# Second layer norm: division of the mean subtraction between the vector engine and Pool

A Trainium2 kernel in raw Bass, reviewed for correctness before it was run.

## The reference

~~~python
import math
import jax, jax.numpy as jnp
from jax import lax
import numpy as np
D_MODEL = 1024
BATCH = 1
SEQ = 256
DEPTH = 2
DEC_BATCH = 8
DEC_SEQ = 1
PAST_LEN = 2048
PAGE_SIZE = 128
MIX_WIDTH = D_MODEL
HG_WIDTH = 3 * D_MODEL // 8
HG_DK = 64
HG_DV = 64
HG_HEADS = HG_WIDTH // HG_DV
RET_WIDTH = 3 * D_MODEL // 8
RET_DV = 64
RET_HEADS = RET_WIDTH // RET_DV
RET_DK = RET_DV // 2
RET_QK = RET_HEADS * RET_DK
S5_WIDTH = MIX_WIDTH - HG_WIDTH - RET_WIDTH
S5_GROUP = 16
S5_GROUPS = S5_WIDTH // S5_GROUP
S5_STATE = 64
D_FF = 4 * D_MODEL
IN_WIDTH = 4 * HG_WIDTH + 2 * RET_QK + 2 * RET_WIDTH + S5_WIDTH
CHUNK = 16
ROPE_BASE = 10000.0
EPS = 1e-5
ALPHA = (2.0 * DEPTH) ** 0.25
BETA = (8.0 * DEPTH) ** -0.25
kernel_name = "hymba_hgrn2_retnet_s5_deepnorm_step"
def _layer_norm(x, w, b):
    xf = x.astype(jnp.float32)
    mu = jnp.mean(xf, -1, keepdims=True)
    var = jnp.mean(jnp.square(xf - mu), -1, keepdims=True)
    return ((xf - mu) * lax.rsqrt(var + EPS) * w + b).astype(x.dtype)
def _rotary(x, pos):
    half = x.shape[-1] // 2
    inv = ROPE_BASE ** (-jnp.arange(half, dtype=jnp.float32) / half)
    ang = pos[:, None] * inv[None, :]
    cos = jnp.cos(ang)[:, None, :]
    sin = jnp.sin(ang)[:, None, :]
    x1, x2 = x[..., :half], x[..., half:]
    return jnp.concatenate([x1 * cos - x2 * sin, x1 * sin + x2 * cos], axis=-1)
def _chunked_gated_linear(q, k, v, log_f, s0):
    bsz, t, h, _ = q.shape
    dv = v.shape[-1]
    q, k, v, log_f = [a.astype(jnp.float32) for a in (q, k, v, log_f)]
    pad = (-t) % CHUNK
    if pad:
        cfg = ((0, 0), (0, pad), (0, 0), (0, 0))
        q, k, v, log_f = [jnp.pad(a, cfg) for a in (q, k, v, log_f)]
    n = (t + pad) // CHUNK
    def chunks(a):
        return a.reshape(bsz, n, CHUNK, h, a.shape[-1])
    q, k, v, log_f = chunks(q), chunks(k), chunks(v), chunks(log_f)
    b = jnp.cumsum(log_f, axis=2)
    causal = jnp.tril(jnp.ones((CHUNK, CHUNK), dtype=bool))[None, None, :, :, None, None]
    diff = b[:, :, :, None] - b[:, :, None, :]
    rel = jnp.where(causal, jnp.exp(jnp.where(causal, diff, 0.0)), 0.0)
    scores = jnp.einsum('bntshk,bnthk,bnshk->bnhts', rel, q, k)
    o_intra = jnp.einsum('bnhts,bnshv->bnthv', scores, v)
    q_dec = q * jnp.exp(b)
    k_dec = k * jnp.exp(b[:, :, -1:] - b)
    chunk_decay = jnp.exp(b[:, :, -1])
    def step(state, inp):
        qd, kd, vc, cd = inp
        o = jnp.einsum('bthk,bhkv->bthv', qd, state)
        state = cd[..., None] * state + jnp.einsum('bshk,bshv->bhkv', kd, vc)
        return state, o
    xs = tuple(jnp.moveaxis(a, 1, 0) for a in (q_dec, k_dec, v, chunk_decay))
    s_final, o_inter = lax.scan(step, s0.astype(jnp.float32), xs)
    o = o_intra + jnp.moveaxis(o_inter, 0, 1)
    o = o.reshape(bsz, n * CHUNK, h, dv)[:, :t]
    return o, s_final.astype(s0.dtype)
def _s5_combine(e1, e2):
    a1r, a1i, b1r, b1i = e1
    a2r, a2i, b2r, b2i = e2
    return (a2r * a1r - a2i * a1i,
            a2r * a1i + a2i * a1r,
            a2r * b1r - a2i * b1i + b2r,
            a2r * b1i + a2i * b1r + b2i)
def _s5_scan(u, log_dt, a_re, a_im, b_re, b_im, c_re, c_im, d, x0_re, x0_im):
    bsz, t, _ = u.shape
    f32 = jnp.float32
    uf = u.astype(f32).reshape(bsz, t, S5_GROUPS, S5_GROUP)
    a_re, a_im = a_re.astype(f32), a_im.astype(f32)
    dt = jnp.exp(log_dt.astype(f32))[:, None]
    mag = jnp.exp(dt * a_re)
    ab_re = mag * jnp.cos(dt * a_im)
    ab_im = mag * jnp.sin(dt * a_im)
    den = a_re * a_re + a_im * a_im
    nr = ab_re - 1.0
    g_re = (nr * a_re + ab_im * a_im) / den
    g_im = (ab_im * a_re - nr * a_im) / den
    b_re, b_im = b_re.astype(f32), b_im.astype(f32)
    bb_re = g_re[..., None] * b_re - g_im[..., None] * b_im
    bb_im = g_re[..., None] * b_im + g_im[..., None] * b_re
    bu_re = jnp.einsum('btgc,gnc->btgn', uf, bb_re)
    bu_im = jnp.einsum('btgc,gnc->btgn', uf, bb_im)
    x0r, x0i = x0_re.astype(f32), x0_im.astype(f32)
    bu_re = bu_re.at[:, 0].add(ab_re * x0r - ab_im * x0i)
    bu_im = bu_im.at[:, 0].add(ab_re * x0i + ab_im * x0r)
    ar = jnp.broadcast_to(ab_re, bu_re.shape)
    ai = jnp.broadcast_to(ab_im, bu_re.shape)
    _, _, xr, xi = lax.associative_scan(_s5_combine, (ar, ai, bu_re, bu_im), axis=1)
    y = (jnp.einsum('gcn,btgn->btgc', c_re.astype(f32), xr)
         - jnp.einsum('gcn,btgn->btgc', c_im.astype(f32), xi))
    y = y.reshape(bsz, t, S5_WIDTH) + d * uf.reshape(bsz, t, S5_WIDTH)
    return y, xr[:, -1].astype(x0_re.dtype), xi[:, -1].astype(x0_im.dtype)
def _layer(x, pos, s_hg, s_rt, s_re, s_im, w_in, lb, hg_norm_w, ret_norm_w,
           s5_log_dt, s5_a_re, s5_a_im, s5_b_re, s5_b_im, s5_c_re, s5_c_im, s5_d,
           s5_glu_w, s5_glu_b, w_out, ln1_w, ln1_b, w_up, w_down, ln2_w, ln2_b):
    f32 = jnp.float32
    bsz, t, _ = x.shape
    proj = jnp.einsum('btd,de->bte', x, w_in)
    sizes = [HG_WIDTH] * 4 + [RET_QK] * 2 + [RET_WIDTH] * 2 + [S5_WIDTH]
    cuts = [int(c) for c in np.cumsum(sizes)[:-1]]
    hq, hf, hi, hg, rq, rk, rv, rg, su = jnp.split(proj, cuts, axis=-1)
    def heads(a, nh):
        return a.reshape(bsz, t, nh, -1)
    lbf = lb.astype(f32)
    zf = hf.astype(f32)
    f_gate = lbf + (1.0 - lbf) * jax.nn.sigmoid(zf)
    log_f = jnp.log(f_gate)
    k_hg = (1.0 - lbf) * jax.nn.sigmoid(-zf)
    o_hg, s_hg_new = _chunked_gated_linear(heads(jax.nn.silu(hq), HG_HEADS), heads(k_hg, HG_HEADS),
                                           heads(hi, HG_HEADS), heads(log_f, HG_HEADS), s_hg)
    o_hg = o_hg * lax.rsqrt(jnp.mean(jnp.square(o_hg), -1, keepdims=True) + EPS)
    o_hg = o_hg * hg_norm_w * jax.nn.silu(heads(hg, HG_HEADS).astype(f32))
    o_hg = o_hg.reshape(bsz, t, HG_WIDTH)
    q_r = _rotary(heads(rq, RET_HEADS).astype(f32), pos)
    k_r = _rotary(heads(rk, RET_HEADS).astype(f32), pos) * (RET_DK ** -0.5)
    log_gamma = jnp.log1p(-jnp.exp2(-5.0 - jnp.arange(RET_HEADS, dtype=f32)))
    log_f_r = jnp.broadcast_to(log_gamma[:, None], (bsz, t, RET_HEADS, RET_DK))
    o_rt, s_rt_new = _chunked_gated_linear(q_r, k_r, heads(rv, RET_HEADS), log_f_r, s_rt)
    mu = jnp.mean(o_rt, -1, keepdims=True)
    var = jnp.mean(jnp.square(o_rt - mu), -1, keepdims=True)
    o_rt = (o_rt - mu) * lax.rsqrt(var + EPS) * ret_norm_w.reshape(RET_HEADS, RET_DV)
    o_rt = o_rt * jax.nn.silu(heads(rg, RET_HEADS).astype(f32))
    o_rt = o_rt.reshape(bsz, t, RET_WIDTH)
    y5, s_re_new, s_im_new = _s5_scan(su, s5_log_dt, s5_a_re, s5_a_im, s5_b_re, s5_b_im,
                                      s5_c_re, s5_c_im, s5_d, s_re, s_im)
    y5 = jax.nn.gelu(y5)
    y5 = y5 * jax.nn.sigmoid(y5 @ s5_glu_w + s5_glu_b)
    mixed = jnp.concatenate([o_hg, o_rt, y5], axis=-1).astype(x.dtype) @ w_out
    x = _layer_norm(ALPHA * x + mixed, ln1_w, ln1_b)
    ff = jnp.square(jax.nn.relu(x @ w_up)) @ w_down
    x = _layer_norm(ALPHA * x + ff, ln2_w, ln2_b)
    return x, s_hg_new, s_rt_new, s_re_new, s_im_new
def setup_inputs(seed: int = 0) -> dict:
    key = jax.random.key(seed)
    ks = jax.random.split(key, 32)
    f32 = jnp.float32
    def nrm(k, shape, scale):
        return scale * jax.random.normal(k, shape, f32)
    n_idx = jnp.arange(S5_STATE, dtype=f32)
    return {
        "x_prompt": nrm(ks[0], (BATCH, SEQ, D_MODEL), 1.0),
        "x_sample": nrm(ks[1], (DEC_BATCH, DEC_SEQ, D_MODEL), 1.0),
        "state_hgrn": nrm(ks[2], (DEPTH, DEC_BATCH, HG_HEADS, HG_DK, HG_DV), 0.3),
        "state_ret": nrm(ks[3], (DEPTH, DEC_BATCH, RET_HEADS, RET_DK, RET_DV), 1.0),
        "state_s5_re": nrm(ks[4], (DEPTH, DEC_BATCH, S5_GROUPS, S5_STATE), 0.3),
        "state_s5_im": nrm(ks[5], (DEPTH, DEC_BATCH, S5_GROUPS, S5_STATE), 0.3),
        "w_in": nrm(ks[6], (DEPTH, D_MODEL, IN_WIDTH), D_MODEL ** -0.5),
        "hgrn_lb_logits": nrm(ks[7], (DEPTH, HG_WIDTH), 0.1),
        "hgrn_norm_w": 1.0 + nrm(ks[8], (DEPTH, HG_DV), 0.02),
        "ret_norm_w": 1.0 + nrm(ks[9], (DEPTH, RET_WIDTH), 0.02),
        "s5_log_dt": jax.random.uniform(ks[10], (DEPTH, S5_GROUPS), f32, math.log(1e-3), math.log(1e-1)),
        "s5_a_re": -0.5 + nrm(ks[11], (DEPTH, S5_GROUPS, S5_STATE), 0.01),
        "s5_a_im": math.pi * n_idx + nrm(ks[12], (DEPTH, S5_GROUPS, S5_STATE), 0.01),
        "s5_b_re": nrm(ks[13], (DEPTH, S5_GROUPS, S5_STATE, S5_GROUP), (2 * S5_GROUP) ** -0.5),
        "s5_b_im": nrm(ks[14], (DEPTH, S5_GROUPS, S5_STATE, S5_GROUP), (2 * S5_GROUP) ** -0.5),
        "s5_c_re": nrm(ks[15], (DEPTH, S5_GROUPS, S5_GROUP, S5_STATE), (2 * S5_STATE) ** -0.5),
        "s5_c_im": nrm(ks[16], (DEPTH, S5_GROUPS, S5_GROUP, S5_STATE), (2 * S5_STATE) ** -0.5),
        "s5_d": nrm(ks[17], (DEPTH, S5_WIDTH), 0.5),
        "s5_glu_w": nrm(ks[18], (DEPTH, S5_WIDTH, S5_WIDTH), S5_WIDTH ** -0.5),
        "s5_glu_b": nrm(ks[19], (DEPTH, S5_WIDTH), 0.01),
        "w_out": nrm(ks[20], (DEPTH, MIX_WIDTH, D_MODEL), BETA * MIX_WIDTH ** -0.5),
        "ln1_w": 1.0 + nrm(ks[21], (DEPTH, D_MODEL), 0.02),
        "ln1_b": nrm(ks[22], (DEPTH, D_MODEL), 0.02),
        "w_up": nrm(ks[23], (DEPTH, D_MODEL, D_FF), D_MODEL ** -0.5),
        "w_down": nrm(ks[24], (DEPTH, D_FF, D_MODEL), BETA * D_FF ** -0.5),
        "ln2_w": 1.0 + nrm(ks[25], (DEPTH, D_MODEL), 0.02),
        "ln2_b": nrm(ks[26], (DEPTH, D_MODEL), 0.02),
    }
def reference(x_prompt, x_sample, state_hgrn, state_ret, state_s5_re, state_s5_im,
              w_in, hgrn_lb_logits, hgrn_norm_w, ret_norm_w, s5_log_dt, s5_a_re, s5_a_im,
              s5_b_re, s5_b_im, s5_c_re, s5_c_im, s5_d, s5_glu_w, s5_glu_b, w_out,
              ln1_w, ln1_b, w_up, w_down, ln2_w, ln2_b):
    f32 = jnp.float32
    lb_prob = jax.nn.softmax(hgrn_lb_logits.astype(f32), axis=0)
    lower_bounds = jnp.cumsum(lb_prob, axis=0) - lb_prob[0:1]
    bp, tp, _ = x_prompt.shape
    pos_p = jnp.arange(tp, dtype=f32)
    pos_s = PAST_LEN + jnp.arange(x_sample.shape[1], dtype=f32)
    zero_hg = jnp.zeros((bp, HG_HEADS, HG_DK, HG_DV), f32)
    zero_rt = jnp.zeros((bp, RET_HEADS, RET_DK, RET_DV), f32)
    zero_s5 = jnp.zeros((bp, S5_GROUPS, S5_STATE), f32)
    yp, ys = x_prompt, x_sample
    hg_p, rt_p, re_p, im_p = [], [], [], []
    hg_s, rt_s, re_s, im_s = [], [], [], []
    for l in range(DEPTH):
        params = (w_in[l], lower_bounds[l], hgrn_norm_w[l], ret_norm_w[l], s5_log_dt[l],
                  s5_a_re[l], s5_a_im[l], s5_b_re[l], s5_b_im[l], s5_c_re[l], s5_c_im[l],
                  s5_d[l], s5_glu_w[l], s5_glu_b[l], w_out[l], ln1_w[l], ln1_b[l],
                  w_up[l], w_down[l], ln2_w[l], ln2_b[l])
        yp, a, b, c, d = _layer(yp, pos_p, zero_hg, zero_rt, zero_s5, zero_s5, *params)
        ys, e, f, g, h = _layer(ys, pos_s, state_hgrn[l], state_ret[l], state_s5_re[l],
                                state_s5_im[l], *params)
        hg_p.append(a); rt_p.append(b); re_p.append(c); im_p.append(d)
        hg_s.append(e); rt_s.append(f); re_s.append(g); im_s.append(h)
    new_hgrn_prompt = jnp.stack(hg_p)
    new_ret_prompt = jnp.stack(rt_p)
    new_s5_re_prompt = jnp.stack(re_p)
    new_s5_im_prompt = jnp.stack(im_p)
    new_hgrn_sample = jnp.stack(hg_s)
    new_ret_sample = jnp.stack(rt_s)
    new_s5_re_sample = jnp.stack(re_s)
    new_s5_im_sample = jnp.stack(im_s)
    return (yp, ys, new_hgrn_prompt, new_ret_prompt, new_s5_re_prompt, new_s5_im_prompt,
            new_hgrn_sample, new_ret_sample, new_s5_re_sample, new_s5_im_sample)
_drawn_inputs = setup_inputs
def setup_inputs(seed=0):
    import zlib
    import numpy as np
    out = dict(_drawn_inputs(seed))
    spreads = {}
    factors = {'hgrn_norm_w': 8.0,
     'ret_norm_w': 8.0,
     's5_a_re': 4.826,
     's5_c_re': 3.554,
     's5_c_im': 3.551,
     's5_glu_w': 7.285,
     's5_glu_b': 8.0}
    for name, (base, spread) in spreads.items():
        noise = np.random.default_rng([zlib.crc32(name.encode()), seed]).standard_normal(out[name].shape)
        drawn = base * np.exp(spread * noise) if base else spread * noise
        out[name] = __import__('jax').numpy.asarray(drawn.astype(out[name].dtype))
    for name, factor in factors.items():
        out[name] = (out[name] * factor).astype(out[name].dtype)
    return out
~~~

## The kernel before

This version failed with a data race:

~~~text
RaceCondition: Single-core race (core 0)
READ(X) without proper synchronization with prior op WRITE(X) which is DVE instruction #608, but this READ is only synchronized with DVE instructions through #606.
Prior Instruction I-10303 : DVE TensorTensor out=[dt.float32@X_set+264:[[2112, 128], [1, 264]]] in=[dt.float32@X_set+264:[[2112, 128], [1, 264]], dt.float32@late_set+5138:[[5760, 128], [1, 264]]] op=AluOpType.subtract  update:S[dve_step]++1
Current Instruction I-10304 : DVE TensorScalarPtr out=[dt.float32@X_set+264:[[2112, 128], [1, 264]]] in=[dt.float32@X_set+264:[[2112, 128], [1, 264]], dt.float32@vecs_set+49:[[134, 128], [1, 1]], dt.float32@scratch_set+2376:[[8448, 128], [1, 264]]] op0=AluOpType.mult reverse0=False op1=AluOpType.mult reverse1=False apply_transpose=False is_tensor_scalar_addr=False is_scalar_tensor_tensor=True is_tensor_tensor_scan=False negate_second_output=False  update:S[scaled2_ready]++1
~~~

Parts that the change does not touch are left out, as marked.

~~~python
from contextlib import ExitStack
import numpy as np
import concourse.bass as bass
from concourse import mybir
ALU = mybir.AluOpType
ACT = mybir.ActivationFunctionType
F32 = mybir.dt.float32
F32R = mybir.dt.float32r
U8 = mybir.dt.uint8
DEPTH = 2
D_MODEL = 1024
SEQ = 256
NSAMP = 8
PAST_LEN = 2048
T = SEQ + NSAMP
KT = D_MODEL // 128
HEADS = 6
DV = 64
HG_FT = HEADS * DV // 128
RET_DK = 32
S5_TILES = 8
FF_TILES = 32
EPS = 1e-5
ALPHA = (2.0 * DEPTH) ** 0.25
LEVELS = 8
S5_STEP = 4
S5_CHUNKS = SEQ // S5_STEP
ROPE_BASE = 10000.0
GELU_C0 = 2.0 * (2.0 / np.pi) ** 0.5
GELU_C1 = GELU_C0 * 0.044715
SU, HF, HQ, HI, RQ, RK, RV, HGT, RG = 0, 2, 5, 8, 11, 13, 15, 18, 21
N_IN = 24
OUT0 = N_IN
UP_A = OUT0 + KT
DOWN_A = UP_A + FF_TILES // 2
UP_B = DOWN_A + 2 * KT
DOWN_B = UP_B + FF_TILES // 2
N_CHUNKS = DOWN_B + 2 * KT
FF_HALF = FF_TILES // 2
CHUNK = 8 * 128
RAW_SLOTS = 3
SPLIT_SLOTS = 3
AHEAD = 2
STREAM_BANKS = 3
def tile_index(c):
    if c < DOWN_A:
        return c
    if c < UP_B:
        return DOWN_A + (c - DOWN_A) // 2
    if c < DOWN_B:
        return DOWN_A + KT + (c - UP_B)
    return DOWN_A + KT + FF_HALF + (c - DOWN_B) // 2
N_TILES = tile_index(N_CHUNKS - 1) + 1
PV = {}
_at = 0
for _name, _n in (("log_dt", 8), ("a_re", 8), ("a_im", 8), ("d", 2), ("glu_b", 2), ("hg_norm", 1), ("ret_norm", 3),
                  ("ln1_w", 8), ("ln1_b", 8), ("ln2_w", 8), ("ln2_b", 8), ("logits", 3)):
    PV[_name] = (_at, _n)
    _at += _n
N_PV = _at
CV = {}
_at = 0
for _name, _n in (("ident", 128), ("head_mean", 128), ("model_mean", 128), ("cos", T), ("sin", T),
                  ("decay", HEADS * 256), ("k_decay", 512), ("gamma", 2), ("eps", 1), ("pair_sum", 2), ("quad_sum", 4), ("steps", S5_CHUNKS)):
    CV[_name] = (_at, _n)
    _at += _n
N_CV = _at
MATS = 512 + 512 + 512 + 512
PLAN = [{c: [] for c in range(N_CHUNKS)} for _ in range(DEPTH)]
def _plan(step, *names, layers=range(DEPTH)):
    for layer in layers:
        PLAN[layer][step] += names
S5_FROM = (11, 2)
LATER = (2, 0)
FIRST_LEVEL = (9, 8)
TABLES_AT = DOWN_B
TABLE_PIECES = [UP_A + 4, UP_A + 8] + [DOWN_A + _c for _c in (2, 4, 5, 6, 8, 9, 10, 12, 13, 14)] + [UP_B + _c for _c in range(1, 15)]
WIDE = T + 2
PIECES = (2, 3, 3, 2, 2, 2, 2, 2, 2)
TABLE_STEPS = len(PIECES)
FIRST_UNITS = 10
ROT_AT = 4
_plan(10, *[("s5_tab_in", 0, _t) for _t in range(4)], layers=(0,))
_plan(11, *[("s5_tab_near", 0, _h) for _h in range(2)], layers=(0,))
for _l in range(DEPTH):
    _plan(S5_FROM[_l], ("s5_sel",), layers=(_l,))
    _plan(S5_FROM[_l] + 1, ("s5_in", 0), layers=(_l,))
    _plan(S5_FROM[_l] + 2, ("s5_in", 1), layers=(_l,))
    _plan((14, 5)[_l], ("s5_in_sample",), layers=(_l,))
for _l in range(DEPTH):
    _s = LATER[_l]
    _plan(FIRST_LEVEL[_l] - 1, ("hg_first", 0), ("hg_first", 1), layers=(_l,))
    _plan(FIRST_LEVEL[_l], ("hg_first", 2), layers=(_l,))
    for _r in range(1, 7):
        _plan(8 + _s + _r, *[("hg_level", _r, _h) for _h in range(2)], layers=(_l,))
    _plan(11, ("tr_hi", 0), ("tr_hi", 1), ("tr_hi_sample",), ("tr_hk_sample",), layers=(_l,))
    _plan((14, 5)[_l], ("s5_out", 0), layers=(_l,))
    _plan((15, 6)[_l], ("s5_out", 1), layers=(_l,))
    _plan((15, 7)[_l], ("s5_out_sample",), layers=(_l,))
    for _f in range(3):
        _plan(13 + _s + _f, ("hg_kv", _f), layers=(_l,))
    _plan((18, 10)[_l], ("glu", 0), ("glu", 1), layers=(_l,))
    _plan(15 + _s, ("hg_far", 0), ("hg_far", 1), layers=(_l,))
    _plan(16, ("tr_rk", 0), ("tr_rk", 1), ("ret_score", 0), ("ret_score", 1), layers=(_l,))
    _plan(16 + _s, ("tr_hkd", 0), ("tr_hkd", 1), layers=(_l,))
    _plan(17, ("ret_score", 2), ("ret_score", 3), layers=(_l,))
    _plan(18, ("tr_rv_sample",), ("tr_rk_sample",), ("tr_rv", 0), ("tr_rv", 1), ("ret_score", 4), ("ret_score", 5), layers=(_l,))
    _plan(17 + _s, ("hg_o_sample",), ("hg_o", 0), ("hg_o", 1), ("hg_o", 2), ("hg_state",), layers=(_l,))
    _plan(19 + _s, ("hg_ms",), layers=(_l,))
    if _l:
        _plan(21, ("hg_rs", 0), ("hg_rs", 1), ("hg_rs", 2), layers=(_l,))
_plan(20, ("ret_kv", 0), ("ret_kv", 1), ("ret_o", 0), ("ret_o", 1), ("ret_o", 2), ("ret_state",))
_plan(21, ("ret_o_sample",))
_plan(22, ("ret_mu", 0), ("ret_mu", 1), ("ret_mu", 2))
_plan(22, ("hg_rs", 0), ("hg_rs", 1), ("hg_rs", 2), layers=(0,))
_plan(OUT0, ("ret_var",), ("ret_rs", 0), ("ret_rs", 1), ("ret_rs", 2))
_plan(DOWN_B + 5, ("ln2_shift", 0), ("ln2_shift", 1))
SUMMED = KT - 2
_plan(DOWN_B + 13, ("ln2_mu", "sum"))
_plan(N_CHUNKS - 1, ("ln2_mu", KT - 2), ("ln2_sq", "sum"), ("ln2_sq", KT - 2), ("ln2_mu", KT - 1), ("ln2_sq", KT - 1))
_plan(OUT0 + 2, ("ln1_shift", 0))
_plan(OUT0 + 3, ("ln1_shift", 1))
_plan(OUT0 + 6, ("ln1_sq", 0), ("ln1_sq", 1), ("ln1_mu", 2), ("ln1_sq", 2))
_plan(OUT0 + 7, ("ln1_mu", 3), ("ln1_sq", 3))
BEHIND_SEVEN = 4
_plan(UP_A, *[(_n, _k) for _k in range(4, KT) for _n in ("ln1_mu", "ln1_sq")])
for _l in range(DEPTH - 1):
    _plan(TABLES_AT, *[("s5_tab_in", _l + 1, _t) for _t in range(4)], layers=(_l,))
    _plan(TABLES_AT + 1, *[("s5_tab_near", _l + 1, _h) for _h in range(2)], layers=(_l,))
UNITS_OF = {"s5_out": lambda u: [],
            **{_n + "_shift": lambda u: [u[:1]] if u[1] == 0 else [] for _n in ("ln1", "ln2")},
            "ln1_mu": lambda u: [u[:1]] if u[1] == 2 else [],
            "ln1_sq": lambda u: [u[:1]] if u[1] == 0 else [],
            **{"ln2_" + _n: lambda u: [u[:1]] if u[1] == "sum" else [] for _n in ("mu", "sq")},
            "hg_first": lambda u: [("hg_level", 0, h) for h in range(2)] if u[1] == 0 else []}
UNIT_ORDER = [(_l, u) for _l in range(DEPTH) for c in range(N_CHUNKS) for u in PLAN[_l][c] for u in UNITS_OF.get(u[0], lambda u: [u])(u)]
UNIT_AT = {u: n for n, u in enumerate(UNIT_ORDER)}
BY_ROW_TILE = ("hg_level", "hg_far", "ret_score")
UNITS_DONE = {}
for _at in UNIT_ORDER:
    if _at[1][0] not in BY_ROW_TILE:
        UNITS_DONE[_at] = len(UNITS_DONE) + 1
MIX_BANKS = 4
UNSPLIT = ((0, 1, 2, 3, 4, 5, 6, 7, 8, 9, 10, 11, 12, 13, 14, 15, 16, 17, 18, 19, 20, 21, 23, 24, 25), (12, 13, 14, 15, 16, 17, 18, 19, 20, 21, 22, 23, 24, 25))
SPLIT = [_n % N_CHUNKS not in UNSPLIT[_n // N_CHUNKS] for _n in range(DEPTH * N_CHUNKS)]
FIRST_SPLIT = [min(_c for _c in range(N_CHUNKS) if _c not in UNSPLIT[_l]) for _l in range(DEPTH)]
BY_POOL = 2
BLOCK = 32
PACKED_LEVELS = 5
def build(nc, xT, weights, vectors, matrices, constants, level_masks, state_hg, state_rt, state_s5,
          y_out, hg_p_out, rt_p_out, s5_p_out, hg_s_out, rt_s_out, s5_s_out):
    with ExitStack() as ctx:
        def sb(name, shape, dt=F32):
            return ctx.enter_context(nc.sbuf_tensor(name, shape, dt))
        def sem(name):
            return ctx.enter_context(nc.semaphore(name))
        w_raw = sb("w_raw", [128, RAW_SLOTS, CHUNK])
        w_high = sb("w_high", [128, SPLIT_SLOTS, CHUNK], F32R)
        w_low = sb("w_low", [128, SPLIT_SLOTS, CHUNK], F32R)
        a_high = sb("a_high", [128, KT, T], F32R)
        a_low = sb("a_low", [128, KT, T], F32R)
        X1 = sb("X1", [128, KT, T])
        MIX = sb("MIX", [128, KT, T])
        rot = sb("rot", [128, 2, S5_TILES, S5_CHUNKS])
        mag_step = sb("mag_step", [128, S5_TILES, S5_CHUNKS])
        s5_near = sb("s5_near", [128, S5_TILES, 128])
        consts = sb("consts", [128, N_CV])
        masks = sb("masks", [128, PACKED_LEVELS, BLOCK], U8)
        vecs = sb("vecs", [128, DEPTH, N_PV])
        mats = sb("mats", [128, MATS])
        s5x0 = sb("s5x0", [128, DEPTH, 2, S5_TILES, NSAMP])
        Cs = sb("Cs", [128, S5_TILES, 32])
        s5xs = sb("s5xs", [128, 2, S5_TILES, NSAMP])
        s5fin = sb("s5fin", [128, 2, S5_TILES])
        par = sb("par", [128, 20, S5_TILES])
        low = sb("low", [128, 8, HG_FT])
        st_p = sb("st_p", [128, 5, DV])
        S_hg = sb("S_hg", [128, HG_FT, NSAMP, DV])
        S_rt = sb("S_rt", [128, 2, NSAMP, DV])
        near = sb("near", [128, 2, HG_FT, 2, 128])
        near_packed = sb("near_packed", [128, 2, 2 * HG_FT, BLOCK])
        V_tok = sb("V_tok", [128, 2, 2, 384])
        head_sd = sb("head_sd", [128, 2, 3, HEADS])
        with ExitStack() as residual_stream:
            X = residual_stream.enter_context(nc.sbuf_tensor("X", [128, KT, T], F32))
            with ExitStack() as mixers:
                def msb(name, shape, dt=F32):
                    return mixers.enter_context(nc.sbuf_tensor(name, shape, dt))
                scratch = msb("scratch", [128, 8448])
                Kg = msb("Kg", [128, HG_FT, T])
                Qg = msb("Qg", [128, HG_FT, T])
                Fg = msb("Fg", [128, HG_FT, SEQ])
                Fs = msb("Fs", [128, HG_FT, NSAMP])
                U = msb("U", [128, 2, T])
                QR = msb("QR", [128, 2, T])
                KR = msb("KR", [128, 2, T])
                late = msb("late", [128, 5760])
        with ExitStack() as mlp:
            def fsb(name, shape, dt=F32):
                return mlp.enter_context(nc.sbuf_tensor(name, shape, dt))
            pre_x = fsb("pre_x", [128, KT * T], F32R)
            h_high = fsb("h_high", [128, FF_HALF, T], F32R)
            h_low = fsb("h_low", [128, FF_HALF, T], F32R)
            relu = fsb("relu", [128, 2, T])
            h_full = fsb("h_full", [128, 2, T])
            pre_a = fsb("pre_a", [128, KT + 2, WIDE], F32R)
            row_sums = fsb("row_sums", [128, 2, 2])
        def flat(a, b):
            return scratch[:, a:b]
        tab_in = late[:, 0:2048].rearrange("p (j r n) -> p j r n", j=S5_TILES, r=2)
        tab_out = late[:, 2048:4608].rearrange("p (r j d c) -> p r j d c", r=2, j=S5_TILES, d=S5_STEP + 1)
        gates = late[:, 0:1584].rearrange("p (a b) -> p a b", a=6)
        v_own = [x.rearrange("p (a b) -> p a b", a=NSAMP) for x in (late[0:NSAMP, 1584:2608], late[0:NSAMP, 2608:3632], scratch[0:NSAMP, 3584:4608])]
        V_OWN = (0, 1, 0, 1, 0, 2)
        vs_tok = late[0:NSAMP, 4608:5376].rearrange("p (a b) -> p a b", a=2)
        ks_tok = late[0:NSAMP, 5376:5760]
        kr_tok = late[0:NSAMP, 3632:3888]
        P1, P2, P3 = flat(0, 512), flat(512, 1024), flat(1024, 1536)
        U_step = flat(1536, 2048).rearrange("p (q s k) -> p q s k", q=4, s=2)
        s5_end = flat(2048, 3072).rearrange("p (r j k) -> p r j k", r=2, j=S5_TILES)
        s5tmp = flat(0, 256).rearrange("p (i r j t) -> p i r j t", i=2, r=2, j=S5_TILES)
        U_wide = flat(8192, 8256).rearrange("p (h q t) -> p h q t", h=2, q=4)
        kt_hg = flat(0, 768).rearrange("p (a b) -> p a b", a=2)
        far = flat(768, 1536).rearrange("p (a b c) -> p a b c", a=2, b=3)
        kt_rt = flat(3072, 3584).rearrange("p (a b) -> p a b", a=2)
        qs_rt = flat(2048, 3072).rearrange("p (a b v) -> p a b v", a=2, b=NSAMP)
        qdec = [flat(3072 + 1536 * i, 3840 + 1536 * i).rearrange("p (a b) -> p a b", a=3) for i in range(2)]
        kdec = [flat(3840 + 1536 * i, 4608 + 1536 * i).rearrange("p (a b) -> p a b", a=3) for i in range(2)]
        level_space = flat(3072, 6144)
        qs_hg = flat(1536, 3072).rearrange("p (a b v) -> p a b v", a=3, b=NSAMP)
        RS = flat(6144, 8448).rearrange("p (a b) -> p a b", a=HEADS)
        head_sq = flat(4608, 4608 + 6 * T).rearrange("p (a b) -> p a b", a=6)
        swapped = X1[:, 0:2, :]
        sig_f, sig_n, gel = X1[:, 0:3, :], X1[:, 3:6, :], X1[:, 6:8, :]
        Gg = X1[:, 3:6, :].rearrange("p a b -> p (a b)")[:, 0:3 * SEQ].rearrange("p (a b) -> p a b", a=3)
        Vf, Y = MIX[:, 0:6, :], MIX[:, 6:8, :]
        sq0 = flat(KT * T, KT * T + T)
        sq_r = flat(KT * T + T, KT * T + 2 * T)
        ln1_shift, ln1_d, ln1_rs = (late[:, 4874 + T * i:4874 + T * i + T] for i in range(3))
        pre_high = [pre_a[:, k, :] for k in range(KT)]
        pre_low = [pre_a[:, KT, :], pre_a[:, KT + 1, :]] + [pre_x[:, WIDE * i:WIDE * i + WIDE] for i in range(KT - 2)]
        sq = flat(0, KT * T).rearrange("p (a b) -> p a b", a=KT)
        def cv(name):
            a, n = CV[name]
            return consts[:, a:a + n]
        def pv(l, name):
            a, n = PV[name]
            return vecs[:, l, a:a + n]
        ident = cv("ident")
        decay = cv("decay").rearrange("p (h t) -> p h t", h=HEADS)
        k_decay = cv("k_decay").rearrange("p (a b) -> p a b", a=2)
        B_s5 = mats[:, 0:512].rearrange("p (s r n) -> p s r n", s=2, r=2)
        C_s5 = mats[:, 512:1024].rearrange("p (j r c) -> p j r c", j=8, r=2)
        glu_w = mats[:, 1024:1536].rearrange("p (k m) -> p k m", k=2)
        BT_s5 = mats[:, 1536:2048].rearrange("p (r j c) -> p r j c", r=2, j=8)
        def by_power(x):
            return x.rearrange("p (r j i c) -> p r j i c", r=2, j=S5_TILES, i=S5_STEP)
        s5_pow_in = (by_power(flat(6144, 8192)), by_power(MIX[:, :, :].rearrange("p a b -> p (a b)")[:, 0:2048]))
        tab_tmp = (flat(0, 1536), V_tok[:, :, :, :].rearrange("p a b c -> p (a b c)"))
        turns = (flat(6144, 8192), MIX[:, :, :].rearrange("p a b -> p (a b)")[:, 0:2048])
        stream_bank = [ctx.enter_context(nc.psum_tensor(f"stream{i}", [128, 512], F32)) for i in range(STREAM_BANKS)]
        mix_bank = [ctx.enter_context(nc.psum_tensor(f"mix{i}", [128, 512], F32)) for i in range(MIX_BANKS)]
        y5_bank = ctx.enter_context(nc.psum_tensor("y5_bank", [128, 2, 256], F32))
        raw_loaded = [sem(f"raw_loaded{i}") for i in range(RAW_SLOTS)]
        vecs_loaded = sem("vecs_loaded")
        x_loaded = [sem(f"x_loaded{i}") for i in range(4)]
        const_loaded, mats_loaded, states_loaded = sem("const_loaded"), sem("mats_loaded"), sem("states_loaded")
        high_ready = sem("high_ready")
        low_ready = sem("low_ready")
        bounds_ready = sem("bounds_ready")
        gate_ready = sem("gate_ready")
        chunk_done = sem("chunk_done")
        tile_free = [sem(f"tile_free{i}") for i in range(STREAM_BANKS)]
        unit_done = sem("unit_done")
        unit_free = [sem(f"unit_free{i}") for i in range(MIX_BANKS)]
        level_done = [sem(f"level_done{h}") for h in range(2)]
        far_done = [sem(f"far_done{h}") for h in range(2)]
        score_done = [sem(f"score_done{h}") for h in range(2)]
        y5_done, y5_free = sem("y5_done"), sem("y5_free")
        u_ready = sem("u_ready")
        sig_ready = sem("sig_ready")
        qsig_ready = sem("qsig_ready")
        gsig_ready = sem("gsig_ready")
        v_ready = sem("v_ready")
        rqk_ready = sem("rqk_ready")
        vtok_ready = sem("vtok_ready")
        vs_ready = sem("vs_ready")
# ... lines 288 to 372 left out
        MIX_ORDER = (0, 1, 2, 6, 7, 3, 4, 5)
# ... lines 374 to 422 left out
        def _(pool):
# ... lines 424 to 453 left out
            for l in range(DEPTH):
# ... lines 455 to 481 left out
                def centre():
                    pool.wait_ge(mean2_copied, l + 1)
                    for m in range(BY_POOL, KT):
                        pool.wait_ge(xc2_ready, 8 * l + m + 1)
                        pool.tensor_tensor(X[:, m, :], X[:, m, :], ln1_d, ALU.subtract).then_inc(pool_centred, 1)
# ... lines 487 to 1278 left out
        def _(dve):
# ... lines 1280 to 1548 left out
            def hgrn_sample_decay(l):
                dve.wait_ge(states_loaded, 32 * (l + 1))
                S = S_hg[:, :, :, :].rearrange("p a b v -> p (a b) v")
                put(tt(S, S, Fs[:, :, :].rearrange("p a b -> p (a b)").unsqueeze(2).broadcast_to([128, 24, DV]), ALU.mult))
            def hgrn_sample_add(l, ft):
                b, fu = got(l, ("hg_kv", ft))
                S = S_hg[:, ft, :, :].rearrange("p b v -> p (b v)")
# ... lines 1556 to 1563 left out
            def ret_sample_add(l, i):
                b, fu = got(l, ("ret_kv", i))
                n = 128 if i == 0 else 64
                S = S_rt[0:n, i, :, :].rearrange("p b v -> p (b v)")
# ... lines 1568 to 1662 left out
            def mixer_end(l):
                for k in range(5):
                    split_a(l, 1, k, MIX, MIX_ORDER[k])
                output_gate(l, 5)
                dve.wait_ge(rsq_ready, 3 * l + 3)
                settle()
                put(tt(MIX[:, 3:6, :], MIX[:, 3:6, :], gates[:, 3:6, :], ALU.mult))
                head_inverse(l, 1, rsd_ready, rrs_ready)
                head_scale(l, "ret_rs", 1, rmix_ready)
                for k in range(5, KT):
                    split_a(l, 1, k, MIX, MIX_ORDER[k])
            def residual(l, m):
                p, fr = tile(l, OUT0 + m)
                if l and m == 0:
                    dve.wait_ge(x2_ready, 8 * l)
                if m < 4:
                    put(stt(X1[:, m, :], X[:, m, :], ALPHA, p, ALU.mult, ALU.add), xraw_ready)
                else:
                    settle()
                    put(tt(X1[:, m, :], X[:, m, :], p, ALU.add), xc_ready)
                free(fr)
            def shift(l, m):
                put(tt(X1[:, m, :], X1[:, m, :], ln1_shift, ALU.subtract), xc_ready)
            def shifted_input(l, m):
                put(stt(X[:, m, :], X[:, m, :], ALPHA, ln1_shift, ALU.mult, ALU.subtract))
            def columns_low(l, ks):
                at, _ = PV["ln1_w"]
                wb = vecs[:, l, at:at + 2 * KT].rearrange("p (j k) -> p k j", j=2)
                for k in ks:
                    put(tt(pre_low[k][:, T:WIDE], wb[:, k, :], pre_high[k][:, T:WIDE].bitcast(F32), ALU.subtract))
            def scaled_low(l, m):
                dve.wait_ge(prehigh_ready, 8 * l + m + 1)
                put(stt(pre_low[m][:, 0:T], X1[:, m, :], pv(l, "ln1_w")[:, m:m + 1], pre_high[m][:, 0:T].bitcast(F32), ALU.mult, ALU.subtract), pre_ready)
            def ln1_step(l, c):
                if OUT0 < c < UP_A:
                    residual(l, c - 1 - OUT0)
                if c == OUT0 + 4:
                    dve.wait_ge(shift_ready, l + 1)
                    settle()
                    for m in range(4):
                        shift(l, m)
                    shifted_input(l, 4)
                    dve.wait_ge(columns_ready, l + 1)
                    columns_low(l, (0, 1))
                if c == OUT0 + 5:
                    shifted_input(l, 5)
                    for m in (0, 1):
                        scaled_low(l, m)
                if c == OUT0 + 6:
                    shifted_input(l, 6)
                    shifted_input(l, 7)
                    columns_low(l, range(2, KT - 1))
                    for m in (2, 3):
                        scaled_low(l, m)
                if c == OUT0 + 7:
                    columns_low(l, (KT - 1,))
                    for m in (4, 5):
                        scaled_low(l, m)
                    residual(l, 7)
                    for m in (6, 7):
                        scaled_low(l, m)
                if c == UP_A:
                    b, fu = got(l, ("ln1_sq",))
                    dve.wait_ge(mean_ready, 2 * l + 2)
                    put(tt(sq_r, b[:, 0:T], sq0, ALU.subtract), var_ready)
                    free(fu)
            def linear(l, m):
                dve.wait_ge(sums_ready, 16 * l + m + 1)
                p, fr = tile(l, UP_A + m)
                put(stt(relu[:, m % 2, :], ln1_d, row_sums[:, m % 2, 0:1], p, ALU.mult, ALU.subtract))
                free(fr)
                if m == 0:
                    dve.wait_ge(deviation_ready, l + 1)
                    chain(dve.reciprocal(ln1_rs, sq0))
                put(tt(relu[:, m % 2, :], relu[:, m % 2, :], ln1_rs, ALU.mult), linear_ready)
            def ln1_scale(l, m):
                chain(tt(X1[:, m, :], X1[:, m, :], ln1_d, ALU.subtract))
                put(stt(X1[:, m, :], X1[:, m, :], pv(l, "ln1_w")[:, m:m + 1], ln1_rs, ALU.mult, ALU.mult), xn_ready)
            def residual_down(l, m):
                p, fr = tile(l, DOWN_B + 2 * m + 1)
                put(tt(X[:, m, :], X[:, m, :], p, ALU.add), raw2_ready if m < 3 else xc2_ready)
                free(fr)
            def ln2_shifted(l, m, s=None):
                put(tt(X[:, m, :], X[:, m, :], ln1_shift, ALU.subtract), s)
            def ln2_step(l, c):
                k = c - DOWN_B
                if k % 2 == 0:
                    residual_down(l, k // 2 - 1)
                if k == 7:
                    dve.wait_ge(shift2_ready, l + 1)
                    for m in range(3):
                        ln2_shifted(l, m, xc2_ready)
                    ln2_shifted(l, 3)
                    settle()
                if k == 9:
                    for m in range(4, KT):
                        ln2_shifted(l, m)
                    settle()
                if k == 8:
                    settle()
                    chain(tt(relu[:, 0, :], X[:, 2, :], X[:, 3, :], ALU.add))
                if k in (10, 12):
                    settle()
                    put(tt(relu[:, 0, :], relu[:, 0, :], X[:, k // 2 - 1, :], ALU.add), xsum2_ready if k // 2 == SUMMED else None)
                if k == 9:
                    dve.wait_ge(xsq2_ready, 8 * l + 2)
                    chain(tt(relu[:, 1, :], X1[:, 0, :], X1[:, 1, :], ALU.add))
                if k in (10, 11, 13, 15):
                    m = 2 if k == 10 else (k - 5) // 2
                    dve.wait_ge(xsq2_ready, 8 * l + m + 1)
                    chain(tt(relu[:, 1, :], relu[:, 1, :], X1[:, m, :], ALU.add), sqsum2_ready if m + 1 == SUMMED else None)
            def half_down(l, m):
                p, fr = tile(l, DOWN_A + 2 * m + 1)
                dve.wait_ge(x1_ready, 8 * l + m + 1)
                put(stt(X[:, m, :], X1[:, m, :], ALPHA, p, ALU.mult, ALU.add))
                free(fr)
            def hidden(l, m):
                n = FF_HALF * l + m - FF_HALF
                dve.wait_ge(relu_ready, n + 1)
                put(tt(h_full[:, m % 2, :], relu[:, m % 2, :], relu[:, m % 2, :], ALU.mult), hfull_ready)
            def hidden_low(l, m):
                dve.wait_ge(hhigh_ready, 32 * l + m + 1)
                put(tt(h_low[:, m % FF_HALF, :], h_full[:, m % 2, :], h_high[:, m % FF_HALF, :].bitcast(F32), ALU.subtract), h_ready)
            def norm(l):
                def centred(m):
                    put(tt(X[:, m, :], X[:, m, :], ln1_d, ALU.subtract))
                settle()
                ms, fs = got(l, ("ln2_sq",))
                dve.wait_ge(mean2_ready, l + 1)
                put(tt(sq_r, ms[:, 0:T], sq0, ALU.subtract), var2_ready)
                free(fs)
                dve.wait_ge(mean2_copied, l + 1)
                centred(0)
                dve.wait_ge(deviation2_ready, l + 1)
                chain(dve.reciprocal(sq_r, sq0))
                def scaled(m):
                    if m >= BY_POOL:
                        dve.wait_ge(pool_centred, (KT - BY_POOL) * l + m - BY_POOL + 1)
                    put(stt(X[:, m, :], X[:, m, :], pv(l, "ln2_w")[:, m:m + 1], sq_r, ALU.mult, ALU.mult), scaled2_ready)
                scaled(0)
                centred(1)
                scaled(1)
                for m in range(KT):
                    if m + 2 < KT:
                        scaled(m + 2)
                    if l + 1 < DEPTH:
                        dve.wait_ge(ahigh_ready, 24 * (l + 1) + m + 1)
                        put(stt(a_low[:, m, :], X[:, m, :], pv(l, "ln2_b")[:, m:m + 1], a_high[:, m, :].bitcast(F32), ALU.add, ALU.subtract), a_ready)
            dve.wait_ge(vecs_loaded, 16)
            lg = [pv(l, "logits") for l in range(DEPTH)]
            chain(tt(low[:, 4, :], lg[0], lg[1], ALU.max))
            chain(tt(low[:, 2, :], lg[0], low[:, 4, :], ALU.subtract))
            chain(tt(low[:, 3, :], lg[1], low[:, 4, :], ALU.subtract))
            first_table = s5_tables(0)
            def pieces(n):
                for _ in range(n):
                    next(first_table, None)
            pieces(2)
            split_low(0)
            for m in range(KT):
                split_a(0, 0, m, X, m)
            split_low(1)
            dve.wait_ge(softmax_exp, 1)
            chain(tt(low[:, 4, :], low[:, 0, :], low[:, 1, :], ALU.add))
            chain(dve.reciprocal(low[:, 4, :], low[:, 4, :]))
            chain(tt(low[:, 2, :], low[:, 0, :], low[:, 4, :], ALU.mult))
            chain(tt(low[:, 3, :], low[:, 1, :], low[:, 4, :], ALU.mult))
            chain(tt(low[:, 0, :], low[:, 2, :], low[:, 2, :], ALU.subtract))
            chain(tt(low[:, 3, :], low[:, 2, :], low[:, 3, :], ALU.add))
            chain(tt(low[:, 1, :], low[:, 3, :], low[:, 2, :], ALU.subtract))
            for l in range(DEPTH):
                chain(ts(low[:, 6 + l, :], low[:, l, :], -1.0, 1.0, ALU.mult, ALU.add), bounds_ready if l == DEPTH - 1 else None)
            for l in range(DEPTH):
                for c in range(N_CHUNKS):
                    n = l * N_CHUNKS + c
                    if split_late(n + 1):
                        split_low(n + 1)
                    if not split_late(n + AHEAD):
                        split_low(n + AHEAD)
                    if l == 0 and c < TABLE_STEPS:
                        pieces(PIECES[c])
                    if l == 0 and c == TABLE_STEPS:
                        run(first_table)
                        dve.wait_ge(const_loaded, 48)
                    if c < N_IN:
                        mixer_work(l, c)
                        if c == N_IN - 1:
                            mixer_end(l)
                    elif c <= UP_A:
                        ln1_step(l, c)
                        if c == UP_A:
                            table = s5_tables(l + 1) if l + 1 < DEPTH else iter(())
                    elif c <= DOWN_A:
                        m = c - 1 - UP_A
                        linear(l, m)
                        if m:
                            hidden_low(l, m - 1)
                        if c == DOWN_A:
                            hidden_low(l, m)
                            ln1_scale(l, 0)
                    elif c < UP_B:
                        m = (c - DOWN_A) // 2
                        if (c - DOWN_A) % 2:
                            if m + 1 < KT:
                                ln1_scale(l, m + 1)
                            split_a(l, 2, m, X1, m)
                        else:
                            half_down(l, m - 1)
                    elif c <= DOWN_B:
                        if c == UP_B:
                            half_down(l, KT - 1)
                        else:
                            hidden(l, c - 1 - UP_B + FF_HALF)
                            hidden_low(l, c - 1 - UP_B + FF_HALF)
                    else:
                        ln2_step(l, c)
                    if c in TABLE_PIECES:
                        next(table, None)
                    if c == TABLES_AT:
                        run(table)
                    if c == N_CHUNKS - 1:
                        residual_down(l, KT - 1)
                norm(l)
def _pack_weights(w_in, w_out, w_up, w_down):
    a = 384
    seg = {"hq": 0, "hf": a, "hi": 2 * a, "hg": 3 * a, "rq": 4 * a, "rk": 4 * a + 192, "rv": 4 * a + 384, "rg": 5 * a + 384, "su": 6 * a + 384}
    pad = np.zeros((DEPTH, D_MODEL, 64), w_in.dtype)
    def cut(name, n):
        return w_in[:, :, seg[name]:seg[name] + n]
    cols = np.concatenate([cut("su", 256), cut("hf", a), cut("hq", a), cut("hi", a), cut("rq", 192), pad, cut("rk", 192), pad,
                           cut("rv", a), cut("hg", a), cut("rg", a)], axis=2)
    def by_tiles(w):
        m = w.shape[2] // 128
        return w.reshape(DEPTH, KT, 128, m, 128).transpose(0, 3, 2, 1, 4).reshape(DEPTH, m, 128, CHUNK)
    up = by_tiles(w_up)
    down = w_down.reshape(DEPTH, 2, 2, 8, 128, KT, 128).transpose(0, 1, 5, 2, 4, 3, 6).reshape(DEPTH, 2, 2 * KT, 128, CHUNK)
    out = (by_tiles(cols), by_tiles(w_out), up[:, :FF_HALF], down[:, 0], up[:, FF_HALF:], down[:, 1])
    return np.ascontiguousarray(np.concatenate(out, axis=1))
def _columns(x, tiles):
    return x.reshape(DEPTH, tiles, 128).transpose(2, 0, 1)
def _constants():
    c = np.zeros((128, N_CV), np.float32)
    def put(name, value):
        a, n = CV[name]
        c[:, a:a + n] = value
    put("ident", np.eye(128))
    put("head_mean", np.kron(np.eye(2), np.ones((64, 64))) / 64)
    put("model_mean", 1.0 / D_MODEL)
    half = RET_DK // 2
    inv = np.float32(ROPE_BASE) ** (-np.arange(half, dtype=np.float32) / np.float32(half))
    pos = np.concatenate([np.arange(SEQ), np.full(NSAMP, PAST_LEN)]).astype(np.float32)
    ang = (inv[:, None] * pos[None, :]).astype(np.float32).astype(np.float64)
    p = np.arange(128) % 32
    cos, sin = np.cos(ang)[p % half], np.sin(ang)[p % half] * np.where(p < half, -1.0, 1.0)[:, None]
    put("cos", cos), put("sin", sin)
    log_gamma = np.log1p(-np.exp2(-5.0 - np.arange(HEADS))).astype(np.float32).astype(np.float64)
    s, t = np.arange(128)[:, None], np.arange(256)[None, :]
    dec = np.where(t >= s, np.exp(log_gamma[:, None, None] * np.maximum(t - s, 0)), 0.0)
    put("decay", dec.transpose(1, 0, 2).reshape(128, -1))
    left = 255 - np.arange(256)
    kd = np.zeros((2, 128, 256))
    kd[:, :, :192] = np.exp(left[:, None] * np.repeat(log_gamma, RET_DK)[None, :]).reshape(2, 128, 192)
    put("k_decay", kd.transpose(1, 0, 2).reshape(128, 512))
    g = np.zeros((128, 2))
    g[:, 0] = np.repeat(np.exp(log_gamma[:4]), 32)
    g[:64, 1] = np.repeat(np.exp(log_gamma[4:]), 32)
    put("gamma", g)
    put("eps", EPS)
    put("steps", S5_STEP * np.arange(S5_CHUNKS))
    put("pair_sum", np.kron(np.eye(2), np.ones((64, 1))))
    put("quad_sum", np.kron(np.eye(4), np.ones((32, 1))))
    masks = np.zeros((128, PACKED_LEVELS, BLOCK), np.uint8)
    s, t = np.arange(128)[:, None] % BLOCK, np.arange(BLOCK)[None, :]
    masks[:, 0, :] = (s >> 1 == t >> 1) & (s <= t)
    for L in range(1, PACKED_LEVELS):
        masks[:, L, :] = (s >> (L + 1) == t >> (L + 1)) & ((s >> L) & 1 == 0) & ((t >> L) & 1 == 1)
    return c, masks
def kernel(**inputs):
    import concourse.bacc as bacc
    from concourse.bass_utils import run_bass_kernel_spmd
    a = {k: np.asarray(v) for k, v in inputs.items()}
# ... lines 1944 to 1957 left out
    put("hg_norm", _columns(np.tile(a["hgrn_norm_w"], (1, 2)), 1))
# ... lines 1959 to 1986 left out
    ins = [nc.dram_tensor("in_" + n, v.shape, mybir.dt.from_np(v.dtype), kind="ExternalInput").ap() for n, v in arrays.items()]
    out_shapes = {"y": (128, KT, T), "hg_p": (DEPTH, 128, 3, DV), "rt_p": (DEPTH, 128, 2, DV), "s5_p": (DEPTH, 128, 2, 8),
                  "hg_s": (DEPTH, 128, 3, NSAMP, DV), "rt_s": (DEPTH, 128, 2, NSAMP, DV), "s5_s": (DEPTH, 128, 2, 8, NSAMP)}
    out_aps = [nc.dram_tensor("out_" + n, s, F32, kind="ExternalOutput").ap() for n, s in out_shapes.items()]
# ... lines 1991 to 2004 left out
~~~

## The change

The end of each layer subtracts the row mean from the eight tiles of X and multiplies by the reciprocal deviation and `ln2_w`. The version before shared the subtraction between DVE (tiles 0 and 1) and Pool (tiles 2 to 7). Its DVE sequence read tile 1 straight after writing it, and the race detector stopped there. This version sets `BY_POOL` to 1, so Pool centres tiles 1 to 7, and DVE keeps only tile 0, whose subtraction is finished by the time the reciprocal has been waited for.

~~~diff
--- before.py
+++ after.py
@@ -143,9 +143,9 @@
 MIX_BANKS = 4
 UNSPLIT = ((0, 1, 2, 3, 4, 5, 6, 7, 8, 9, 10, 11, 12, 13, 14, 15, 16, 17, 18, 19, 20, 21, 23, 24, 25), (12, 13, 14, 15, 16, 17, 18, 19, 20, 21, 22, 23, 24, 25))
 SPLIT = [_n % N_CHUNKS not in UNSPLIT[_n // N_CHUNKS] for _n in range(DEPTH * N_CHUNKS)]
 FIRST_SPLIT = [min(_c for _c in range(N_CHUNKS) if _c not in UNSPLIT[_l]) for _l in range(DEPTH)]
-BY_POOL = 2
+BY_POOL = 1
 BLOCK = 32
 PACKED_LEVELS = 5
 def build(nc, xT, weights, vectors, matrices, constants, level_masks, state_hg, state_rt, state_s5,
           y_out, hg_p_out, rt_p_out, s5_p_out, hg_s_out, rt_s_out, s5_s_out):
@@ -1799,9 +1799,8 @@
                     if m >= BY_POOL:
                         dve.wait_ge(pool_centred, (KT - BY_POOL) * l + m - BY_POOL + 1)
                     put(stt(X[:, m, :], X[:, m, :], pv(l, "ln2_w")[:, m:m + 1], sq_r, ALU.mult, ALU.mult), scaled2_ready)
                 scaled(0)
-                centred(1)
                 scaled(1)
                 for m in range(KT):
                     if m + 2 < KT:
                         scaled(m + 2)
~~~

## The check

The check is the build for the chip, then a run in the instruction-level simulator with its race detector on. The run must end, and the outputs must be finite and agree with the reference within bounds. The ways it can end:

A. it passes
B. a data race: two accesses to the same memory (SBUF, PSUM or DRAM) that nothing orders, a PSUM bank conflict among them
C. a semaphore race: a wait that different increments can meet, or an increment or clear that is not ordered with a wait and can change what the wait sees
D. deadlock or hang: instructions wait on each other for ever, whether the build finds the cycle, the simulator stops, or the run times out
E. NaN or inf turns up in an output or on the way
F. wrong values: finite, but they differ from the reference by more than the check allows
G. a read of memory that was never written or still holds another tile's data, or an access out of bounds
H. the build refuses the kernel: no space, an operand or instruction that the hardware rules do not allow, or a check of the builder such as low-precision accumulation
I. the chip stops the program with an error

## The review, before the run

**The reported race.** `centred(1)` wrote `X[:, 1, :]` as DVE instruction #608, and `scaled(1)` read it while synchronised only through #606. The Trainium skill, "VectorE: DVE Perf Modes", says the pipeline drain does not make a same-engine read-after-write safe, so the report was a real fault. The DVE write is now gone. `m >= BY_POOL` holds for m = 1, so `scaled(1)` first waits on `pool_centred`.

**Tile 0.** `centred(0)` is still on DVE, followed by `chain(dve.reciprocal(sq_r, sq0))`. The old report shows synchronisation through #606. Counting back from #608 (`centred(1)`) over #607 (`scaled(0)`), #606 is that reciprocal. Both `X[:, 0, :]` (#605) and `sq_r` (#606) are therefore settled before `scaled(0)`.

**`pool_centred` counts.** Pool runs `range(BY_POOL, KT)`, which is now 1 to 7, so seven increments per layer.
- DVE waits for `(KT - BY_POOL) * l + m - BY_POOL + 1`, which is 7l + m.
- In layer 0, tile 1 waits for 1 and tile 7 for 7. In layer 1 the waits are 8 to 14.
- Tile m is Pool's m-th increment of its layer, so each wait names exactly its own tile.

**Pool's read of tile 1.** It waits for `xc2_ready` at 8l + 2. Increments 1 to 3 come from `ln2_shifted(l, m, xc2_ready)` at k = 7, and 4 to 8 from `residual_down` for m = 3 to 7. The second increment is the last DVE write of `X[:, 1, :]` before centring. `residual_down(1)` signals `raw2_ready`, so it does not disturb the count.

**Pool's write over earlier readers of tile 1.**
- The shift units read it before `shift2_ready`, and DVE waits on that before shifting.
- The DVE running sum takes tiles 2 to 5 only: `X[:, 2, :]`, `X[:, 3, :]`, then k = 10 and 12.
- PE's mean takes that sum plus tiles 6 and 7.
- The square of tile 1 is finished before DVE passes `xsq2_ready` at 8l + 2, at k = 9. Later DVE increments feed the mean, and Pool waits on `mean2_copied` at l + 1.
- Tiles 2 to 7 already used this same ordering.

**Pool against DVE on other data.** Both only read `ln1_d`. `scaled(7)` waits for Pool's last increment, so later reuse of `late` sees Pool finished through DVE. Each of Pool's `centre()` instructions reads and writes a tile of its own and only reads `ln1_d`, and none touches a partition another Q7 core wrote in the preceding Pool instruction, so they need no extra wait between them.

**Deadlock.** DVE now meets Pool at `scaled(1)` instead of `scaled(2)`. Pool's `centre()` needs `mean2_copied`, which DVE itself has already passed, and `xc2_ready` at up to 8l + 8, which DVE raised at the last `residual_down`. Nothing in `centre()` needs `scaled2_ready`, so there is no cycle.

**Downstream.** `scaled2_ready` still rises eight times per layer in tile order, and `a_low` still waits on `ahigh_ready` at 24(l+1) + m + 1. In layer 1, `residual` waits on `x2_ready`. The removed instruction incremented `dve_step`. The helpers that count it are not shown, but `put`, `chain` and `settle` appear to count as the program is built, and no later read used `centred(1)` as its fence.

**Build and numerics.** Pool performs the same fp32 SBUF subtraction with the same shape as tiles 2 to 7, and PSUM is not involved. The two-input DVE operations may block Pool on the shared SBUF port, which the Trainium skill, "SBUF — State Buffer", describes as a lock. That costs time only. The arithmetic is unchanged.

**Least trusted place.** The hidden part of the Pool stream and any unseen wait on `pool_centred` deserve the least trust. A consumer with the old six-per-layer count hard-coded would be wrong. Both visible users derive their numbers from `BY_POOL`. The old run also stopped in layer 0, so layer 1's tail was not exercised by that run.

A 0.90, B 0.05, C 0.01, D 0.015, E 0.003, F 0.012, G 0.005, H 0.003, I 0.002.

Forecast: A

## The result

The version passed the check. It also gave the right result on a Trainium2 chip.

## Why

**The read that raced has a different writer now.** In the earlier run, `centred(1)` wrote tile 1 of `X` on DVE. The next DVE instruction, `scaled(1)`, read the tile without waiting for that write. The offset 264 in the report is tile 1, and `vecs_set+49` is `ln2_w` tile 1 of layer 0.

After the change, `for m in range(BY_POOL, KT)` makes Pool subtract the mean from tile 1. `if m >= BY_POOL` is true for m = 1, so `scaled(1)` first runs `dve.wait_ge(pool_centred, ...)`. The increment sits on Pool's own `tensor_tensor`, so it reports the completed write.

**The counts agree.** Pool raises `pool_centred` seven times a layer, for tiles 1 to 7 in order. The wait `(KT - BY_POOL) * l + m - BY_POOL + 1` becomes 7l + m. That is 1 to 7 in layer 0 and 8 to 14 in layer 1, so each wait names its own tile's increment.

A literal six per layer would have broken this. In layer 1, tile 1 would then wait for 7, which layer 0 already reached, and DVE could read the tile before Pool had centred it. Layer 0 would still look right. This variant was not run.

**Both halves of the edit are needed.** With `BY_POOL` at 1 and `centred(1)` kept, Pool and DVE would both subtract from tile 1, and nothing visible would order the two. With `centred(1)` dropped and `BY_POOL` left at 2, no engine would centre tile 1, and the values would be wrong. Neither was run.

**Pool's read of tile 1 is ordered.** Pool waits on `xc2_ready` for 8l + 2. At k = 7, `ln2_shifted(l, m, xc2_ready)` supplies increments 1 to 3 for tiles 0 to 2. `residual_down` supplies 4 to 8 for tiles 3 to 7, and for m below 3 it raises `raw2_ready` instead. The second increment is therefore the shift of tile 1, DVE's last write to that tile before `scaled(1)`. The earlier loop began at tile 2 with a wait for 8l + 3, so the new first wait is lower by one and still exact.

**Tile 0 stays on DVE.** `centred(0)` is followed by `dve.wait_ge(deviation2_ready, l + 1)` and `chain(dve.reciprocal(sq_r, sq0))`, and only then by `scaled(0)`. The earlier run got past `scaled(0)` in layer 0 and stopped at the later `scaled(1)`, so that order was already accepted. In code order, `centred(1)` had no chained instruction between it and its reader, while `centred(0)` does.

**No cycle.** On DVE, the last `residual_down` and the wait on `mean2_copied` come before `scaled(1)`. Pool's visible waits in `centre()` are `mean2_copied` and `xc2_ready`. In each layer DVE has issued its eight raises of `xc2_ready` and has passed the wait on `mean2_copied` before it first waits on `pool_centred`.

**Not settled.** The bodies of `put`, `chain` and `settle` and the call of `centre()` lie in lines left out. The passing run shows that the whole works, without showing which wait in those lines carries a given order. How much time the extra Pool tile costs or saves was not measured.

## On a chip

A simulator pass leaves open how long Pool and DVE block each other, since the Trainium skill, "SBUF — State Buffer", says that a DVE instruction with two SBUF inputs and a Pool instruction that reads SBUF contend for an exclusive port. The chip run gave the right result, which answers for values; nothing shown measures the time.

## The review in hindsight

The forecast was right. The deciding step was the count "which is 7l + m", together with the remark that `m >= BY_POOL` now holds for m = 1: the racing write left DVE and its reader gained an exact wait. The check that the second `xc2_ready` increment is DVE's last earlier write of tile 1 covered Pool's read, and the paragraph on earlier readers covered Pool's write as far as the printed code allows.

One step rested on an inference. Placing the tile 0 write at #605 assumes that the report numbers DVE instructions one by one, which nothing printed says. A firmer argument was available: the earlier run passed `scaled(0)` before it stopped at `scaled(1)`.

"Tiles 2 to 7 already used this same ordering" is true of the two waits in `centre()`, which guard every tile that Pool centres. The earlier run stopped before `scaled(2)`, so DVE's wait on `pool_centred` had not been tested, and nothing printed says how far Pool had got.

## What to carry to other kernels

When a tile's work moves from one engine to another, check four places together: the new producer's loop range, the old producer's call, the consumer's condition for waiting, and the per-layer factor in the wait value. Check also that the new producer's own waits cover the last earlier write of the tile and every earlier reader of it. Work the wait out for the second layer as well, because a stale factor can be met by increments left from the first. A DVE write read by the next DVE instruction needs a wait, and moving the write to another engine, with the reader waiting on that instruction's completion semaphore, is one way to supply it.
